# A change to a kernel

A Trainium2 kernel in raw Bass. Each change is traced through the code before it is run; then its result is given, and at the end why.

## The inputs

From the reference program:

~~~python
D_MODEL = 1024
BATCH = 1
SEQ = 1024
DEPTH = 1
GRID_W = 64
CTX_LEN = 256
MLA_HEADS = 8
QK_NOPE = 64
QK_ROPE = 32
V_HEAD = 64
Q_LORA = 384
KV_LORA = 256
Q_BLOCK = 128
ROPE_THETA = 10000.0
MLA_SCALE = (QK_NOPE + QK_ROPE) ** -0.5
M_HEADS = 4
M_DQK = 64
M_DV = 128
CHUNK = 128
N_EXPERTS = 32
TOP_K = 4
D_FF = 1024
SWIGLU_LIMIT = 7.0
SWIGLU_ALPHA = 1.702
MOE_BLOCK = 128
EPS = 1e-6
MLA_WIDTH = MLA_HEADS * V_HEAD
MLSTM_WIDTH = M_HEADS * M_DV
MIX_WIDTH = MLA_WIDTH + MLSTM_WIDTH
IN_SPLITS = (Q_LORA, KV_LORA, QK_ROPE, M_HEADS * M_DQK, M_HEADS * M_DQK, MLSTM_WIDTH, MLSTM_WIDTH, 4 * M_HEADS)
IN_WIDTH = sum(IN_SPLITS)
kernel_name = "hybrid_mla_mlstm_moe_dit_block"
_drawn_inputs = setup_inputs
def setup_inputs(seed: int = 0) -> dict:
    key = jax.random.key(seed)
    ks = jax.random.split(key, 24)
    L, D = DEPTH, D_MODEL
    nrm = lambda k, shape, scale: jax.random.normal(k, shape, jnp.float32) * scale
    gain = lambda k, shape: 1.0 + nrm(k, shape, 0.05)
    b_gates = (nrm(ks[9], (L, 4, M_HEADS), 0.3) + jnp.array([0.0, 3.0, 0.0, 3.0], jnp.float32)[None, :, None]).reshape(L, 4 * M_HEADS)
    return {
        "x": nrm(ks[0], (BATCH, SEQ, D), 1.0),
        "c": nrm(ks[1], (BATCH, D), 1.0),
        "ctx": nrm(ks[2], (BATCH, CTX_LEN, D), 1.0),
        "c_ctx": nrm(ks[3], (D,), 1.0),
        "w_mod": nrm(ks[4], (L, D, 6 * D), D ** -0.5),
        "b_mod": nrm(ks[5], (L, 6 * D), 0.01),
        "norm1_g": gain(ks[6], (L, D)),
        "w_in": nrm(ks[7], (L, D, IN_WIDTH), D ** -0.5),
        "b_gates": b_gates,
        "q_norm_g": gain(ks[8], (L, Q_LORA)),
        "w_uq": nrm(ks[10], (L, Q_LORA, MLA_HEADS * (QK_NOPE + QK_ROPE)), Q_LORA ** -0.5),
        "kv_norm_g": gain(ks[11], (L, KV_LORA)),
        "w_ukv": nrm(ks[12], (L, KV_LORA, MLA_HEADS * (QK_NOPE + V_HEAD)), KV_LORA ** -0.5),
        "m_norm_g": gain(ks[13], (L, MLSTM_WIDTH)),
        "w_out": nrm(ks[14], (L, MIX_WIDTH, D), MIX_WIDTH ** -0.5),
        "norm2_g": gain(ks[15], (L, D)),
        "router_w": nrm(ks[16], (L, D, N_EXPERTS), D ** -0.5),
        "router_b": nrm(ks[17], (L, N_EXPERTS), 0.01),
        "w_gu": nrm(ks[18], (L, N_EXPERTS, D, 2 * D_FF), D ** -0.5),
        "b_gu": nrm(ks[19], (L, N_EXPERTS, 2 * D_FF), 0.01),
        "w_down": nrm(ks[20], (L, N_EXPERTS, D_FF, D), D_FF ** -0.5),
        "b_down": nrm(ks[21], (L, N_EXPERTS, D), 0.01),
        "final_norm_g": gain(ks[22], (D,)),
    }
def setup_inputs(seed=0):
    import zlib
    import numpy as np
    out = dict(_drawn_inputs(seed))
    spreads = {}
    factors = {'q_norm_g': 6.347, 'router_b': 3.201, 'b_gu': 8.0, 'b_down': 8.0}
    for name, (base, spread) in spreads.items():
        noise = np.random.default_rng([zlib.crc32(name.encode()), seed]).standard_normal(out[name].shape)
        drawn = base * np.exp(spread * noise) if base else spread * noise
        out[name] = __import__('jax').numpy.asarray(drawn.astype(out[name].dtype))
    for name, factor in factors.items():
        out[name] = (out[name] * factor).astype(out[name].dtype)
    return out
~~~

## The kernel

This version passes the check below. Parts that the changes do not touch are left out, as marked.

~~~python
from collections import namedtuple
from contextlib import contextmanager
import numpy as np
import concourse.bass as bass
from concourse import mybir
F32 = mybir.dt.float32
F32R = mybir.dt.float32r
BF16 = mybir.dt.bfloat16
I32 = mybir.dt.int32
U32 = mybir.dt.uint32
ALU = mybir.AluOpType
ACT = mybir.ActivationFunctionType
AX = mybir.AxisListType
P = 128
D = 1024
KD = D // P
SEQ = 1024
CTX = 256
TX = SEQ // P
TC = CTX // P
NT = TC + TX
KEYS = SEQ + CTX
EPS = 1e-6
QL, KVL, NOPE, ROPE, VH, HEADS = 384, 256, 64, 32, 64, 8
MH, MQK, MV = 4, 64, 128
NE, TOPK, FF = 32, 4, 1024
# ... lines 27 to 37 left out
M_G1, M_SH2, M_SC2, M_G2 = (D * i for i in range(2, 6))
# ... lines 39 to 42 left out
    def sem(name):
        taken.append(nc.alloc_semaphore(f"{phase}_{name}"))
        return taken[-1]
# ... lines 46 to 48 left out
    def __init__(self, eng, sem, start=0):
        self.eng, self.sem, self.start, self.n = eng, sem, start, 0
    def done(self, ins):
        ins.then_inc(self.sem, 1)
        self.n += 1
        self.eng.wait_ge(self.sem, self.start + self.n)
# ... lines 55 to 60 left out
    def at(self, name, shape, dt, offset):
        return self.nc.alloc_sbuf_tensor_at(name, shape, dt, offset=offset)
    def run(self, offset, items):
        out = []
        for name, shape, dt in items:
            out.append(self.at(name, shape, dt, offset))
            size = int(np.prod(shape[1:])) * (2 if dt == BF16 else 4)
            offset += -(-size // 32) * 32
        return out, offset
# ... lines 70 to 76 left out
        s_mm, s_kept, s_t = sem("mod_rows_done"), sem("mod_rows_kept"), sem("mod_rows_transposed")
# ... lines 78 to 85 left out
        m.s_x = [sem("xtile_in0"), sem("xtile_in1")]
# ... lines 87 to 91 left out
        junk, st = m.at("junk0", [P, D], BF16, m.R1 + 32768 + 4 * KEYS + 16384), m.at("stats0", [P, 16], F32, m.R1 + 6 * 4096)
# ... lines 93 to 193 left out
def phase_projection(nc, a, m, PS):
    ROWS = 64
    QK_, KVK = QL // P, KVL // P
    NA = 2 * MH * MQK
    with semaphores(nc, "projection") as sem:
# ... lines 199 to 208 left out
        s_oh, s_ol, s_sh, s_sl = sem("ogate_weights_hi"), sem("ogate_weights_lo"), sem("sweep_hx_hi_ready"), sem("sweep_hx_lo_ready")
# ... lines 210 to 220 left out
        (wm,), end = m.run(o_lat, [("later_wmod", [P, KD, 512], F32)])
        assert end <= m.W
        (xn, bm), end = m.run(SB0 + 4608, [("xn", [P, D], F32), ("later_bmod", [P, TX, P], F32)])
# ... lines 224 to 237 left out
        (junk, st, mraw, mrow0, mrow1), end = m.run(after_hx + 8192, [
            ("junk", [P, D], BF16), ("stats", [P, 16], F32), ("later_raw", [P, P], F32),
            ("later_row0", [P, P], F32), ("later_row1", [P, P], F32)])
        assert end <= 229344
        mrow, xt = (mrow0, mrow1), (m.x0, m.x1)
        (cqn, ckvn, krn, krt, selp, kw0, kw1), end = m.run(after_hx, [
            ("cqn", [P, QL], F32), ("ckvn", [P, KVL], F32), ("krn", [P, ROPE], F32), ("krt", [P, ROPE], F32),
            ("selp", [ROWS, 4, P], F32), ("kw0", [P, MH, MQK], F32), ("kw1", [P, MH, MQK], F32)])
        assert end <= after_hx + 8192
        (gg, gab, gln, ra, rwi, rem, rm, rws, mprev, rdec, m.qcol, m.dcol), end = m.run(m.wA_at, [
            ("gates", [P, NT, P], F32), ("gab", [P, NT, 8], F32), ("gln", [P, NT, 8], F32),
            ("ra", [ROWS, KEYS], F32), ("rwi", [ROWS, KEYS], F32), ("rem", [ROWS, KEYS], F32),
            ("rm", [ROWS, KEYS], F32), ("rws", [ROWS, KEYS], F32), ("mprev", [ROWS, NT + 1], F32), ("rdec", [ROWS, NT], F32),
            ("qcol", [P, 4, NT, 8], F32), ("dcol", [P, 4, NT], F32)])
        assert end <= m.R1
        ri, rf, rb = ra, rwi, rem
        (m.mkT,), end = m.run(m.R1, [("mkT", [P, 2, SEQ], F32)])
# ... lines 255 to 261 left out
        (cst0, cst1), end = m.run(m.R1 + 5 * 4096, [("cst0", [P, 2, MV + 1], F32), ("cst1", [P, 2, MV + 1], F32)])
# ... lines 263 to 266 left out
        T = PS[:, 6:8, :].rearrange("p b n -> p (b n)")
# ... lines 268 to 282 left out
        with nc.Block() as block:
# ... lines 284 to 356 left out
                def rstd(ssq, out, n, signal):
                    chain.done(act.activation(st[:, 3:4], ssq, ACT.Ln, bias=m.eps[:, 0:1], scale=1.0 / n))
                    act.activation(out, st[:, 3:4], ACT.Exp, scale=-0.5).then_inc(signal, 1)
# ... lines 360 to 457 left out
            def _(dve):
# ... lines 459 to 589 left out
                def columns(pair):
                    dve.wait_ge(s_qc, pair + 1)
                    src = PS[:, G0:G0 + 3, :].rearrange("p b (x d r) -> p (b x) d r", d=2, r=32)
# ... lines 593 to 657 left out
            def _(pe):
                def x_transposes(t):
                    pe.wait_ge(s_xn, t + 1)
                    for k in range(KD):
                        tr = pe.transpose(T[:, k * P:(k + 1) * P], xn[:, k * P:(k + 1) * P], m.ident[:, :])
# ... lines 663 to 720 left out
                def gate_transposes():
# ... lines 722 to 724 left out
                    for t in range(NT):
                        tr = pe.transpose(rows[:, t * P:(t + 1) * P], gg[:, t, :], m.ident[:, :])
                    tr.then_inc(s_gT, 1)
                def column_transposes(pair, tiles):
# ... lines 729 to 732 left out
                    for q, r in enumerate(tiles):
                        for t in range(NT):
                            x = q * NT + t
                            tr = pe.transpose(rows[:, x * ROWS:(x + 1) * ROWS], r[:, t * P:(t + 1) * P], m.ident[0:ROWS, 0:ROWS])
                    if pair:
                        pe.wait_ge(s_cst, 3)
                        for c in range(4):
                            tr = pe.matmul(PS[:, G0 + 2, 256 + c * NT:256 + (c + 1) * NT], selp[:, c, :], rdec[:, :], start=True, stop=True)
# ... lines 741 to 787 left out
def phase_mlstm(nc, a, m, PS):
# ... lines 789 to 791 left out
    with semaphores(nc, "mlstm") as sem:
# ... lines 793 to 796 left out
        (m.hsum,), end = m.run(m.W, [("hsum", [P, TX, MH * MV], F32)])
        (ptt0, ptt1, ewt0, ewt1, qw0, qw1, other, small), end = m.run(end, [
            ("ptt0", [P, MH, P], F32), ("ptt1", [P, MH, P], F32), ("ewt0", [P, MH, P], F32), ("ewt1", [P, MH, P], F32),
            ("qw0", [P, 2, P], F32), ("qw1", [P, 2, P], F32), ("other", [P, MH * MV], F32), ("small", [P, 3, MH], F32)])
# ... lines 801 to 810 left out
        EARLY = [(wq0[:, :, 0:NOPE + ROPE], uq[:, :, 0, :]), (wk0[:, :, :], ukv[:, :, 0, 0:NOPE]),
# ... lines 812 to 823 left out
        with nc.Block() as block:
            @block.sync
            def _(sp):
                for x, i, d in STEPS[4:]:
# ... lines 828 to 830 left out
                    if x - 5 < len(EARLY):
                        dst, src = EARLY[x - 5]
# ... lines 833 to 933 left out
def phase_attention(nc, a, m, PS):
# ... lines 935 to 941 left out
    with semaphores(nc, "attention") as sem:
# ... lines 943 to 956 left out
        items, end = m.run(base, [
            ("attnT", [P, HEADS // 2, SEQ], F32), ("qTh0", [AUG, SEQ], F32R), ("qTh1", [AUG, SEQ], F32R),
            ("qTl0", [DQ, SEQ], F32R), ("qTl1", [DQ, SEQ], F32R), ("kTl1", [DQ, KEYS], F32R)])
        m.attnT, qTh0, qTh1, qTl0, qTl1, kTl1 = items
        assert end <= m.early_at
        items, end = m.run(m.early_end, [
            ("negmax", [P, NQ], F32), ("acc0", [P, HALF], F32),
            ("pairI", [P, VH], F32), ("qraw", [DQ, SEQ], F32), ("rtmp", [P, HALF], F32),
            ("msv", [P, 4, MH], F32), ("msln", [P, MH], F32)])
# ... lines 966 to 969 left out
        (kTh0, kTh1, kTl0), end = m.run(m.R1, [
            ("kTh0", [AUG, KEYS], F32R), ("kTh1", [AUG, KEYS], F32R), ("kTl0", [DQ, KEYS], F32R)])
# ... lines 972 to 982 left out
        m.out_early, m.out_early_end = m.run(o_cq, [
            ("g1bc", [P, D], F32), ("s2bc", [P, D], F32), ("sh2bc", [P, D], F32), ("n2bc", [P, D], F32),
            ("rw", [P, KD, NE], F32), ("rbbc", [P, NE], F32)])
        m.out_early = m.out_early + [m.at("ox0", [P, D], F32, base + 4 * TX * MH * MV), m.at("ox1", [P, D], F32, base + 4 * TX * MH * MV + 8192)]
        g1bc, s2bc, sh2bc, n2bc, rw, rbbc, x0, x1 = m.out_early
# ... lines 988 to 1001 left out
        with nc.Block() as block:
# ... lines 1003 to 1054 left out
            def _(act):
# ... lines 1056 to 1114 left out
                for k in range(m.W_EARLY):
                    act.activation(m.w_hi[k][:, :], m.w_out[:, k, :], ACT.Copy).then_inc(s_wh, 1)
                sums_inverse(HEADS - 1, 1)
            @block.vector
            def _(dve):
# ... lines 1120 to 1146 left out
                def max_rows(h, j, half):
                    dve.wait_ge(s_nt, 2 * h + (half + 1))
                    rows = qTh[j][DQ:AUG, half * HALF:(half + 1) * HALF].rearrange("r (c n) -> r c n", c=HQ)
                    dve.tensor_tensor(rows, PS[0:HQ, R0, 0:P].unsqueeze(1).to_broadcast([HQ, HQ, P]),
                                      m.ident[0:HQ, 0:HQ].unsqueeze(2).to_broadcast([HQ, HQ, P]), ALU.mult).then_inc(s_nr, 1)
# ... lines 1152 to 1154 left out
                def output(h, j, half):
                    dve.wait_ge(s_rc, 2 * h + (half + 1))
                    halves = m.attnT[VH * j:VH * j + VH, :, :].rearrange("p c (a n) -> p (c a) n", a=2)
# ... lines 1158 to 1161 left out
                def mixer_gate(h):
                    c, x, o = Chain(dve, s_gc, 6 * h), row_tile(m.hsum, h), row_tile(m.og, h)
                    v, r, tmp = msv[:, 0, :], msv[:, 1, :], msv[:, 3, :]
                    dve.wait_ge(s_gr, h + 1)
                    dve.tensor_scalar(v, msv[:, 2, :], 1.0 / MV, EPS, ALU.mult, ALU.add).then_inc(s_gc, 1)
                    dve.scalar_tensor_tensor(out=tmp, in0=r, scalar=-0.5, in1=r, op0=ALU.mult, op1=ALU.mult).then_inc(s_gc, 1)
# ... lines 1168 to 1223 left out
            def _(pe):
# ... lines 1225 to 1233 left out
                def project_k(h, j):
                    pe.wait_ge(s_qr, h + 1)
                    for c, (lo, w) in enumerate(((0, 512), (512, KH - 512))):
# ... lines 1237 to 1248 left out
                def scores(h, j, u):
# ... lines 1250 to 1256 left out
                    for c, (lo, w) in enumerate(CH):
                        mm = pe.matmul(PS[:, S0 + c, 0:w], qTh[j][0:DQ, u * P:(u + 1) * P], kTh[j][0:DQ, lo:lo + w], start=True, stop=True)
                    mm.then_inc(s_s, 1)
                def max_rows(h, half):
# ... lines 1261 to 1263 left out
                    pe.transpose(PS[0:HQ, R0, 0:P], negmax[:, HQ * half:HQ * half + HQ], m.ident[:, :]).then_inc(s_nt, 1)
                def key_scores(h, j, n):
                    t, q = n % NT, slice(n // NT * HALF, (n // NT + 1) * HALF)
# ... lines 1267 to 1275 left out
                    for i, (k, x, rows) in enumerate(((kTh, qTh, AUG), (kTl, qTh, DQ), (kTh, qTl, DQ))):
# ... lines 1277 to 1308 left out
                def body(h, j, more):
# ... lines 1310 to 1322 left out
                    for n, (half, which) in enumerate(todo):
# ... lines 1324 to 1335 left out
def phase_output(nc, a, m, PS):
    with semaphores(nc, "output") as sem:
        s_pad, s_bi, s_bp = sem("padding_rows_stored"), sem("expert_biases_in"), sem("expert_bias_parts")
        s_x = [sem("x_in0"), sem("x_in1")]
        s_cd, s_sel = sem("out_chain_dve"), sem("group_selector_ready")
        s_wh, s_wl = sem("w_out_hi_ready"), sem("w_out_lo_ready")
        s_tc, s_ch, s_cl = sem("mlstmT_in_psum"), sem("catT_hi_ready"), sem("catT_lo_ready")
        s_mm, s_x2 = sem("mixed_projected"), sem("residual_ready")
        s_ssq, s_xv, s_xr = sem("x2_square_sum"), sem("x2_variance"), sem("x2_rstd_raw")
        s_h2, s_th, s_tha, s_thd = sem("h2_ready"), sem("h2T_in_psum"), sem("h2T_lo_kept"), sem("h2T_hi_kept")
        s_lp, s_lpk, s_lg, s_lgd = sem("logit_parts_in_psum"), sem("logit_parts_kept"), sem("logits_in_psum"), sem("logits_kept")
# ... lines 1347 to 1352 stand in the diff
        m.s_w = [nc.alloc_semaphore(f"weights_in{c}") for c in range(NW)]
# ... lines 1354 to 1362 stand in the diff
            ("xst", [P, 8], F32)])
        h20, h21, x20, x21, junk, _, ch0, ch1, cl0, cl1, xst = items
        xt, x2, h2, catTh, catTl = (x0, x1), (x20, x21), (h20, h21), (ch0, ch1), (cl0, cl1)
        BC = 512
        (bias_f, bhi), end = m.run(end, [("bias_f", [96, 2 * FF], F32), ("bhi", [96, BC], BF16)])
        assert end <= 193440, end
        (m.bias3, m.logits), end = m.run(BIAS_AT, [("bias3", [96, 2 * FF], BF16), ("logits", [P, TX, NE], F32)])
# ... lines 1370 to 1373 left out
        m.oh = m.at("oh", [P, TX * TOPK, NE], F32, 193440)
        (m.mask, m.ixf, lanes), end = m.run(205472 + 5 * 4096, [("mask", [P, TX, NE], F32), ("ixf", [P, TX, TOPK], F32), ("lanes", [P, NE], F32)])
        assert end <= 229344
        bdn, g2rows = bias_f[0:NE, 0:D], bias_f[0:NE, D:2 * D]
        xsrc = a["x"].rearrange("b (t p) d -> (b t) p d", p=P)
        acc = a["acc"].rearrange("(t p) d -> t p d", p=P)
        h2d = a["h2"].rearrange("(t p) d -> t p d", p=P)
# ... lines 1381 to 1386 stand in the diff
                sp.wait_ge(s_z, 1)
                for t in range(TX, TX + 2):
                    sp.dma_start(acc[t], junk[:, :]).then_inc(s_pad, 16)
                    sp.dma_start(h2d[t], junk[:, :]).then_inc(s_pad, 16)
                for t in range(TX):
                    j = t % 2
                    if t == TX - 1:
                        sp.wait_ge(s_mm, TX)
                        sp.dma_start(m.grid[:, :], a["grid"][:, 0:GRID_W]).then_inc(m.s_grid, 16)
                        m.load_weights(sp, 0, 0, m.s_w[0])
                    sp.wait_ge(s_x2, t + 1)
                    if t + 2 < TX:
                        sp.dma_start(xt[j][:, :], xsrc[t + 2]).then_inc(s_x[j], 16)
                    sp.dma_start(acc[t], x2[j][:, :]).then_inc(s_sx[j], 16)
                    if t == 3:
                        sp.wait_ge(s_bp, 28)
                        sp.dma_start(bdn, a["b_down"].rearrange("l e n -> (l e) n")).then_inc(s_di, 16)
                        sp.dma_start(g2rows, a["mod"][0:1, M_G2:M_G2 + D].to_broadcast([NE, D])).then_inc(s_di, 16)
# ... lines 1405 to 1410 left out
                    sp.wait_ge(s_h2, t + 1)
                    sp.dma_start(h2d[t], h2[j][:, :]).then_inc(s_sh[j], 16)
            @block.gpsimd
            def _(pool):
                c = Chain(pool, s_bp)
                pool.memset(junk[:, :], 0.0).then_inc(s_z, 1)
                pool.wait_ge(s_z, 1)
                for g in range(4):
                    pool.tensor_copy(selg[32 * g:32 * g + NE, :], m.ident[32 * g:32 * g + NE, 32 * g:32 * g + NE]).then_inc(s_sel, 1)
                    pool.wait_ge(s_sel, g + 1)
                pool.wait_ge(s_bi, 48)
                for lo in range(0, 2 * FF, BC):
                    cols = slice(lo, lo + BC)
                    c.done(pool.tensor_copy(bhi[:, :], bias_f[:, cols]))
                    c.done(pool.tensor_copy(m.bias3[0:32, cols], bhi[0:32, :]))
                    c.done(pool.tensor_tensor(bias_f[:, cols], bias_f[:, cols], bhi[:, :], ALU.subtract))
                    c.done(pool.tensor_copy(bhi[:, :], bias_f[:, cols]))
                    c.done(pool.tensor_copy(m.bias3[32:64, cols], bhi[32:64, :]))
                    c.done(pool.tensor_tensor(bias_f[:, cols], bias_f[:, cols], bhi[:, :], ALU.subtract))
# ... lines 1430 to 1435 stand in the diff
                def cat_hi(t, j):
                    act.activation(catTh[j][:, 0:4, :], m.attnT[:, :, t * P:(t + 1) * P], ACT.Copy)
                    act.wait_ge(s_tc, t + 1)
# ... lines 1439 to 1450 stand in the diff
                    act.activation(xst[:, 2:3], xst[:, 3:4], ACT.Exp, scale=-0.5).then_inc(s_xr, 1)
                cat_hi(0, 0)
                for k in range(m.W_EARLY, KD):
                    act.activation(whi[k][:, :], m.w_out[:, k, :], ACT.Copy).then_inc(s_wh, 1)
# ... lines 1455 to 1468 stand in the diff
                def newton(v, r, tmp):
# ... lines 1470 to 1476 stand in the diff
                    for k in range(4):
# ... lines 1478 to 1492 stand in the diff
                    ch.done(dve.max_index(out=m.ix[:, t, :], in_max=m.mx[:, t, :], in_values=m.logits[:, t, :]))
                    if t == 0:
                        dve.wait_ge(s_ln32, 16)
                    ch.done(dve.tensor_copy(m.ixf[:, t, :], m.ix[:, t, 0:TOPK]))
                    js = slice(TOPK * t, TOPK * t + TOPK)
                    ch.done(dve.tensor_tensor(m.oh[:, js, :], lanes.rearrange("p (o e) -> p o e", o=1).to_broadcast([P, TOPK, NE]),
                                              m.ixf[:, t, :].unsqueeze(2).to_broadcast([P, TOPK, NE]), ALU.is_equal))
                    dve.tensor_reduce(m.mask[:, t, :], m.oh[:, js, :].rearrange("p k e -> p e k"), AX.X, ALU.add)
                ch = Chain(dve, s_ohc)
                def residual(t, j):
                    dve.wait_ge(s_mm, t + 1)
                    if t >= 2:
                        dve.wait_ge(s_x[j], 8 * (t - j))
                        dve.wait_ge(s_sx[j], 8 * (t - j))
                        dve.wait_ge(s_sh[j], 8 * (t - j))
# ... lines 1508 to 1539 stand in the diff
            def _(pe):
                def mlstm_transposes(t):
                    if t > 0:
                        pe.wait_ge(s_ch, t)
                        pe.wait_ge(s_cl, t)
# ... lines 1545 to 1581 stand in the diff
                    pe.wait_ge(s_ch, t + 1)
# ... lines 1583 to 1604 stand in the diff
NWIDE0 = N192 + 2
N32 = NWIDE0 + 3
C_ONE, NS = 3 * NPAIR, 30
NBLK = C_ONE + NX + NS
GRID_W = 256
G_CAP, G_COL, G_VISIT, G_KEY = 139, 140, 141, 144
# ... lines 1611 to 1613 left out
def visit_plan():
# ... lines 1615 to 1621 left out
    for r, place in enumerate(wide + mixed + alone + full + narrow + least + [(192, 0, 0)]):
        cap[r], col[r], visit[r] = place
    return cap, col, visit
def expert_weights(a, m):
    w, end = m.run(SB0 + 4608, [(f"w{c}", [P, 2048], F32) for c in range(NW)])
# ... lines 1627 to 1629 left out
    def load(sp, e, c, signal):
        if c < 8:
            for g in range(2):
                src = gu_src[e, c // 4][:, 2 * (c % 4):2 * (c % 4) + 2, g, :]
                sp.dma_start(wv[c][:, :, g, :], src).then_inc(signal, 16)
        else:
            src = dn_src[e][:, 2 * (c - 8):2 * (c - 8) + 2, :]
            sp.dma_start(w[c].rearrange("p (k n) -> p k n", k=2), src).then_inc(signal, 16)
    return w, end, load
def phase_route(nc, a, m, PS):
    TK = TX * TOPK
    with semaphores(nc, "route") as sem:
# ... lines 1642 to 1655 left out
        items, end = m.run(m.after_grid, [
            ("ones", [P, P], F32), ("upper", [P, P], F32),
            ("gt", [P, TX, TOPK], F32), ("gsum", [P, TX], F32),
            ("ohc", [P, TK, NE], F32), ("resets", [P, NE, TX], F32), ("gpair", [P, TX, 2, NE], F32),
            ("rank", [P, TX, NE], F32), ("tot", [P, NE, TX], F32), ("over", [P, TX, NE], F32),
            ("nb", [P, NE], F32), ("b1", [P, NE], F32), ("b0", [P, NE], F32), ("code", [P, TK], F32),
            ("codei", [P, TK], I32), ("coli", [P, TK], I32), ("lanei", [P, TK], I32),
            ("colf", [P, TK], F32), ("lanef", [P, TK], F32)])
        first_sel = m.at("first_sel", [P, 2, TX, P], BF16, end + 8 * TX * P)
        more, end = m.run(end, [
            ("rowsel", [P, TK, P], F32), ("colsel", [P, TK, NBLK], F32), ("pairs", [P, TK, 2, NBLK], F32),
            ("b1d", [NE, NE], F32), ("b1c", [NE, 1], F32), ("cmpT", [NE, NS], F32), ("nbi", [P, NE], I32), ("ohg", [P, TK, NE], F32),
            ("blk", [P, NE + NS], F32), ("tokf", [P, NBLK], F32), ("empty", [P, NBLK], F32),
            ("zeros", [P, NE], F32), ("key", [P, NE], F32), ("above", [P, NE, NE], F32), ("place", [P, NE], F32),
            ("plan", [NE, 2, NE], F32), ("expm", [NE, NE], F32), ("expr", [NE, 1], F32), ("visitm", [NE, NE], F32),
# ... lines 1671 to 1677 left out
        m.gT = m.at("gT", [P, TX, P], F32, BIAS_AT)
        m.E = slice(96, 96 + NE)
        (m.tokens, m.gates, m.table, m.esel), m.free = m.run(TABLES_AT, [
            ("tokens", [P, NBLK], I32), ("gates", [P, NBLK], F32), ("table", [P, NE + NS + 1], I32), ("esel", [96, NE + NS], BF16)])
        m.gmat = m.at("gmat", [P, TX, NE], F32, m.free)
        assert m.free + 4 * TX * NE <= HIDDEN_AT
        m.xg = [m.at("xg0", [P, D], F32, HIDDEN_AT + 16384), m.at("xg1", [P, D], F32, BIAS_AT - 4096)]
# ... lines 1685 to 1688 left out
        with nc.Block() as block:
# ... lines 1690 to 1697 left out
            def _(pool):
                gs = gt.rearrange("p t k -> p (t k)")
                pool.wait_ge(s_gs, 1)
                pool.tensor_tensor(ohg[:, :, :], oh[:, :, :], gs.unsqueeze(2).to_broadcast([P, TK, NE]), ALU.mult).then_inc(s_ohg, 1)
# ... lines 1702 to 1704 left out
                pool.tensor_tensor(first_of[:, :], tok1, tok1[:, 0:1].to_broadcast([P, TX]), ALU.subtract).then_inc(s_fn, 1)
                pool.tensor_tensor(first_no[:, :, 0], mask[:, :, 0], lane.to_broadcast([P, TX]), ALU.mult).then_inc(s_fn, 1)
# ... lines 1707 to 1716 left out
                for p in range(2):
                    pool.indirect_dma_start(out=m.xg[p][:, :], out_offset=None, in_=a["h2"],
                                            in_offset=bass.IndirectOffsetOnAxis(ap=first_tok[:, p:p + 1], axis=0)).then_inc(m.s_first, 16)
                for c in range(TX // CH):
                    n, js = TOPK * CH, slice(TOPK * CH * c, TOPK * CH * (c + 1))
                    pool.wait_ge(s_cs, c + 1)
                    pool.tensor_tensor(pairs[:, js, 1, :], colsel[:, js, :], gs[:, js].unsqueeze(2).to_broadcast([P, n, NBLK]), ALU.mult).then_inc(s_pair, 1)
            @block.scalar
            def _(act):
# ... lines 1726 to 1728 left out
                for c in range(2):
                    for t in range(TX):
                        ins = act.activation(first_sq[:, c, t, :], iota, ACT.Square, scale=-1.0, bias=first_at[:, c, t:t + 1])
# ... lines 1732 to 1736 left out
                act.activation(m.gT[m.E, :, :].rearrange("p t n -> p (t n)"), PS[m.E, 4:6, :].rearrange("p b n -> p (b n)"), ACT.Copy)
                for t in range(TX):
                    js = slice(TOPK * t, TOPK * t + TOPK)
                    act.wait_ge(s_cs, t // CH + 1)
                    act.activation(pairs[:, js, 0, :], colsel[:, js, :], ACT.Copy, scale=tok1[:, t:t + 1]).then_inc(s_tp, 1)
# ... lines 1742 to 1772 left out
            def _(dve):
# ... lines 1774 to 1786 left out
                dve.tensor_tensor(gt[:, :, :], gt[:, :, :], bc(gsum[:, :].unsqueeze(2), [P, TX, TOPK]), ALU.mult).then_inc(s_gs, 1)
# ... lines 1788 to 1830 left out
                for c in range(TX // CH):
# ... lines 1832 to 1836 left out
                    dve.tensor_tensor(colsel[:, js, :], bc(grid[:, 0:NBLK].unsqueeze(1), [P, n, NBLK]),
                                      bc(colf[:, js].unsqueeze(2), [P, n, NBLK]), ALU.is_equal).then_inc(s_cs, 1)
                    dve.tensor_tensor(rowsel[:, js, :], bc(iota.unsqueeze(1), [P, n, P]), bc(lanef[:, js].unsqueeze(2), [P, n, P]), ALU.is_equal).then_inc(s_mask, 1)
# ... lines 1840 to 1865 left out
def phase_experts(nc, a, m, PS):
# ... lines 1867 to 1870 left out
    with semaphores(nc, "experts") as sem:
# ... lines 1872 to 1875 left out
        s_sel, s_g, s_sg, s_gc = sem("selector_ready"), sem("gate_clamped"), sem("silu_ready"), sem("gate_column_ready")
# ... lines 1877 to 1880 left out
        items, end = m.run(SB0 + 4608 + NW * 8192, [(f"wh{c}", [P, 2048], F32R) for c in range(SLOTS)] + [(f"wl{c}", [P, 2048], F32R) for c in range(SLOTS)])
        wh, wl = items[:SLOTS], items[SLOTS:]
        x_at = end
        (xTh0, xTh1, xTl0, xTl1, hid0, hid1, y1), end = m.run(x_at, [
            ("xTh0", [P, KD, P], F32R), ("xTh1", [P, KD, P], F32R), ("xTl0", [P, KD, P], F32R), ("xTl1", [P, KD, P], F32R),
            ("hid0", [P, H], F32), ("hid1", [P, H], F32), ("y1", [P, D], F32)])
        assert end <= BIAS_AT - 4096
        xTr = [m.at(f"xTr{p}", [P, KD, P // 2], F32, x_at + 4096 * p) for p in range(2)]
        (hTh0, hTh1, hTl0, hTl1), end = m.run(HIDDEN_AT, [
            ("hTh0", [P, KD, P], F32R), ("hTh1", [P, KD, P], F32R), ("hTl0", [P, KD, P], F32R), ("hTl1", [P, KD, P], F32R)])
# ... lines 1891 to 1893 left out
        (sel, idxg0, idxg1, idxs0, idxs1, gcol0, gcol1, epsf), end = m.run(m.free, [
            ("sel", [96, P], BF16), ("idxg0", [P, 1], I32), ("idxg1", [P, 1], I32), ("idxs0", [P, 1], I32), ("idxs1", [P, 1], I32),
            ("gcol0", [P, 1], F32), ("gcol1", [P, 1], F32), ("epsf", [P, 1], F32)])
# ... lines 1897 to 1940 left out
        with nc.Block() as block:
            @block.sync
            def _(sp):
# ... lines 1944 to 1988 left out
                for g in range(4):
                    src = a["acc"][2 * g * P:2 * (g + 1) * P, :].rearrange("(t p) d -> p t d", p=P)
# ... lines 1991 to 2252 left out
            def _(act):
                n1 = last_block(act)
                def rows_kept(half, parts, banks, which):
                    act.wait_ge(s_tp, which)
                    for part in sorted(parts, key=lambda part: not part.tiles):
                        p, ks = part.n, slice(4 * half, 4 * half + 4)
# ... lines 2259 to 2262 left out
                def hidden_kept(half, parts, which):
                    act.wait_ge(s_tp, which)
                    for part in sorted(parts, key=lambda part: not part.tiles):
                        p, bank, ks = part.n, part.upper if half else part.lower, slice(4 * half, 4 * half + 4)
# ... lines 2267 to 2350 left out
                def squares(t):
                    act.wait_ge(s_sum, t + 1)
                    act.activation(sqj[:, :], rows[:, t, :], ACT.Square, accum_out=ss[:, t:t + 1]).then_inc(s_ss, 1)
                def rstd(t):
                    col = slice(t, t + 1)
                    act.wait_ge(s_ss, t + 1)
                    act.activation(lg[:, col], ss[:, col], ACT.Ln, bias=epsf[:, 0:1], scale=1.0 / D).then_inc(s_ln, 1)
                    act.activation(var[:, col], ss[:, col], ACT.Identity, bias=epsf[:, 0:1], scale=1.0 / D).then_inc(s_v, 1)
                    act.wait_ge(s_ln, t + 1)
                    act.activation(rs[:, col], lg[:, col], ACT.Exp, scale=-0.5).then_inc(s_r, 1)
# ... lines 2361 to 2365 left out
            def _(dve):
                n1 = last_block(dve)
                def turn_kept(dst, half, parts, banks, which, scale=1.0):
                    hi, lo = dst
                    raw = sum(part.tiles > 0 for part in parts)
                    for part in parts:
                        p, ks = part.n, slice(4 * half, 4 * half + 4)
# ... lines 2373 to 2565 left out
def build_program(nc, a, last=9):
    m = Memory(nc)
    RELEASED.clear()
    a["mod"] = nc.dram_tensor("mod_dram", (1, 6 * D), F32).ap()
    a["acc"] = nc.dram_tensor("acc_dram", (SEQ + 2 * P, D), F32).ap()
    a["rowm"] = nc.dram_tensor("rowm_dram", (NT, 2, MH * P), F32).ap()
    a["roww"] = nc.dram_tensor("roww_dram", (NT, 2, 2, 2 * P), F32).ap()
    a["h2"] = nc.dram_tensor("h2_dram", (SEQ + 2 * P, D), F32).ap()
# ... lines 2574 to 2638 left out
~~~

## The check

Each version is built for the chip and then run in the instruction-level simulator with its race detector on. The run must end, and the outputs must be finite and agree with the reference within bounds. A version can fail by a data race, a semaphore race, a deadlock, NaN or inf, wrong values, a read of memory that it has not written, or a refusal by the build. The simulator fills memory that was never written with NaN and refuses most reads of bytes that still belong to an earlier tile. The race detector takes semaphore waits and drains, with what follows from them, as order. Queue order serves between TensorE's matmuls and transposes, except in the row-tile case below; on another engine it does not order a compute instruction's write after an earlier compute instruction's read, whatever the distance. It also counts as data races, when nothing orders them, two engines on one PSUM bank and 32-partition quadrant, reads included; two matmuls from different row tiles of one tiling mode into one bank and quadrant; and two Pool instructions in which different Q7 cores both read or both write the same 16 partitions, the cores being counted from each operand's start partition. A wait on an engine's compute instruction covers its earlier compute instructions. Most reads of SBUF or PSUM bytes last written under another tensor's name are refused, padding included.

## Change 1, to the kernel above

~~~diff
--- before.py
+++ after.py
@@ -1347,6 +1347,9 @@
         s_sx, s_sh = [[nc.alloc_semaphore(f"{n}_stored{j}") for j in range(2)] for n in ("x2", "h2")]
         s_z, s_ln = sem("zero_rows_set"), sem("x2_log_ready")
         s_di, s_ds = sem("down_biases_in"), sem("down_biases_scaled")
+        s_nc, s_nct, s_rw, s_fc = sem("norm_rows_in"), sem("norm_columns_in_psum"), sem("router_weights_scaled"), sem("fixed_logits_in_psum")
+        s_mmh, s_x2h, s_thh = sem("last_first_half_projected"), sem("last_first_half_residual"), sem("last_first_half_in_psum")
+        s_rs, s_sqh = sem("x2_rstd_ready"), sem("last_half_squares_added")
         m.s_bdn = nc.alloc_semaphore("scaled_down_biases_stored")
         s_mx, s_ln32, s_ohc = sem("top_values_ready"), sem("expert_numbers_in"), sem("one_hot_chain")
         m.s_grid = nc.alloc_semaphore("index_constants_in")
@@ -1354,9 +1357,11 @@
         m.s_rows = s_sx + s_sh
         g1bc, s2bc, sh2bc, n2bc, rw, rbbc, x0, x1 = m.out_early
         whi, wlo = m.w_hi, m.w_lo
-        (selg, part), end = m.run(m.out_early_end, [("selg", [P, NE], F32), ("part", [P, P], F32)])
+        (selg, part, ncol, nrow, rsd), end = m.run(m.out_early_end, [
+            ("selg", [P, NE], F32), ("part", [P, P], F32), ("ncol", [P, 3, KD], F32), ("nrow", [3 * KD, P], F32), ("rsd", [P, TX], F32)])
         assert end <= m.W
-        h2T = m.at("h2T", [P, KD, P], F32, m.W + 8 * TX * MH * MV + 4096)
+        x2T = m.at("x2T", [P, KD, P], F32, m.W + 8 * TX * MH * MV + 4096)
+        shiftc = m.at("shiftc", [P, KD, P], F32, m.W + 8 * TX * MH * MV + 4096)
         items, end = m.run(m.W + 8 * TX * MH * MV + 12288, [
             ("h20", [P, D], F32), ("h21", [P, D], F32), ("x20", [P, D], F32), ("x21", [P, D], F32), ("junk2", [P, D], F32), ("beside", [P, 56], F32),
             ("catTh0", [P, KD, P], F32R), ("catTh1", [P, KD, P], F32R), ("catTl0", [P, KD, P], F32R), ("catTl1", [P, KD, P], F32R),
@@ -1381,6 +1386,8 @@
         with nc.Block() as block:
             @block.sync
             def _(sp):
+                for i, src in enumerate((a["mod"][0:1, M_SC2:M_SC2 + D], a["norm2_g"], a["mod"][0:1, M_SH2:M_SH2 + D])):
+                    sp.dma_start(nrow[KD * i:KD * i + KD, :], src.rearrange("l (k p) -> (l k) p", p=P)).then_inc(s_nc, 16)
                 for g in range(3):
                     sp.dma_start(bias_f[32 * g:32 * g + 32, :], a["b_gu"].rearrange("l e n -> (l e) n")).then_inc(s_bi, 16)
                 sp.dma_start(lanes[:, :], a["grid"][:, 0:NE]).then_inc(s_ln32, 16)
@@ -1430,6 +1437,14 @@
                     c.done(pool.tensor_copy(m.bias3[64:96, cols], bias_f[64:96, cols]))
                 pool.wait_ge(s_di, 32)
                 pool.tensor_tensor(bdn, bdn, g2rows, ALU.mult).then_inc(s_ds, 1)
+                t, j = TX - 1, (TX - 1) % 2
+                pool.wait_ge(s_rs, TX)
+                pool.wait_ge(s_sh[j], 8 * (t - j))
+                pool.tensor_scalar(h2[j][:, :], x2[j][:, :], rsd[:, t:t + 1], None, ALU.mult).then_inc(s_sel, 1)
+                pool.wait_ge(s_sel, 5)
+                pool.tensor_tensor(h2[j][:, :], h2[j][:, :], s2bc[:, :], ALU.mult).then_inc(s_sel, 1)
+                pool.wait_ge(s_sel, 6)
+                pool.tensor_tensor(h2[j][:, :], h2[j][:, :], sh2bc[:, :], ALU.add).then_inc(s_h2, 1)
             @block.scalar
             def _(act):
                 act.preload_act_table_set("natural_log_exp_and_others")
@@ -1439,12 +1454,18 @@
                     for k in range(4):
                         ins = act.activation(catTh[j][:, 4 + k, :], PS[:, 7, k * P:(k + 1) * P], ACT.Copy, scale=m.cols[:, R_MN + k:R_MN + k + 1])
                     ins.then_inc(s_ch, 1)
-                def h2t(t):
-                    act.wait_ge(s_th, t + 1)
-                    act.activation(h2T[:, 0:4, :], PS[:, 4, :].rearrange("p (k n) -> p k n", k=4), ACT.Copy).then_inc(s_tha, 1)
-                def square(t, j):
-                    act.wait_ge(s_x2, t + 1)
-                    act.activation(junk[:, :], x2[j][:, :], ACT.Square, accum_out=xst[:, 0:1]).then_inc(s_ssq, 1)
+                def x2t(t):
+                    act.wait_ge(s_th, t + 1) if t < TX - 1 else act.wait_ge(s_thh, 1)
+                    act.activation(x2T[:, 0:4, :], PS[:, 4, :].rearrange("p (k n) -> p k n", k=4), ACT.Copy).then_inc(s_tha, 1)
+                def squares(t, j):
+                    if t == TX - 1:
+                        act.activation(junk[:, 0:512], x2[j][:, 0:512], ACT.Square, accum_out=xst[:, 5:6]).then_inc(s_sqh, 1)
+                        act.wait_ge(s_x2, t + 1)
+                        act.activation(junk[:, 512:], x2[j][:, 512:], ACT.Square, accum_out=xst[:, 0:1]).then_inc(s_ssq, 1)
+                    else:
+                        act.wait_ge(s_x2, t + 1)
+                        act.activation(junk[:, :], x2[j][:, :], ACT.Square, accum_out=xst[:, 0:1]).then_inc(s_ssq, 1)
+                def rstd(t):
                     act.wait_ge(s_xv, t + 1)
                     act.activation(xst[:, 3:4], xst[:, 1:2], ACT.Ln).then_inc(s_ln, 1)
                     act.wait_ge(s_ln, t + 1)
@@ -1455,14 +1476,19 @@
                 act.wait_ge(s_pad, 64)
                 for t in range(TX + 1):
                     j = t % 2
-                    if t >= 1:
-                        square(t - 1, 1 - j)
+                    if t == TX:
+                        act.wait_ge(s_x2h, 1)
+                        x2t(t - 1)
+                        squares(t - 1, 1 - j)
+                    elif t >= 1:
+                        squares(t - 1, 1 - j)
+                        x2t(t - 1)
                     if t + 1 < TX:
                         if t >= 1:
                             act.wait_ge(s_mm, t)
                         cat_hi(t + 1, 1 - j)
                     if t >= 1:
-                        h2t(t - 1)
+                        rstd(t - 1)
             @block.vector
             def _(dve):
                 c = Chain(dve, s_cd)
@@ -1470,7 +1496,6 @@
                     c.done(dve.tensor_tensor(tmp, r, r, ALU.mult))
                     c.done(dve.tensor_tensor(tmp, tmp, v, ALU.mult))
                     c.done(dve.tensor_scalar(tmp, tmp, -0.5, 1.5, ALU.mult, ALU.add))
-                    c.done(dve.tensor_tensor(r, r, tmp, ALU.mult))
                 def cat_lo(t, j):
                     dve.wait_ge(s_ch, t + 1)
                     dve.tensor_tensor(catTl[j][:, 0:4, :], m.attnT[:, :, t * P:(t + 1) * P], catTh[j][:, 0:4, :].bitcast(F32), ALU.subtract)
@@ -1478,15 +1503,16 @@
                         ins = dve.scalar_tensor_tensor(out=catTl[j][:, 4 + k, :], in0=PS[:, 7, k * P:(k + 1) * P], scalar=m.cols[:, R_MN + k:R_MN + k + 1],
                                                        in1=catTh[j][:, 4 + k, :].bitcast(F32), op0=ALU.mult, op1=ALU.subtract)
                     ins.then_inc(s_cl, 1)
-                def h2t(t):
+                def x2t(t):
                     dve.wait_ge(s_th, t + 1)
-                    dve.tensor_copy(h2T[:, 4:8, :], PS[:, 5, :].rearrange("p (k n) -> p k n", k=4)).then_inc(s_thd, 1)
+                    dve.tensor_copy(x2T[:, 4:8, :], PS[:, 5, :].rearrange("p (k n) -> p k n", k=4)).then_inc(s_thd, 1)
                 def parts(t):
                     dve.wait_ge(s_lp, t + 1)
                     dve.tensor_copy(part[:, :], PS[:, 6, 0:P]).then_inc(s_lpk, 1)
                 def logits(t):
                     dve.wait_ge(s_lg, t + 1)
-                    dve.tensor_tensor(m.logits[:, t, :], PS[:, 6, P:P + NE], rbbc[:, :], ALU.add).then_inc(s_lgd, 1)
+                    dve.scalar_tensor_tensor(out=m.logits[:, t, :], in0=PS[:, 6, P:P + NE], scalar=rsd[:, t:t + 1], in1=rbbc[:, :],
+                                             op0=ALU.mult, op1=ALU.add).then_inc(s_lgd, 1)
                     dve.wait_ge(s_lgd, t + 1)
                     dve.max(out=m.mx[:, t, :], in_=m.logits[:, t, :]).then_inc(s_mx, 1)
                     dve.wait_ge(s_mx, t + 1)
@@ -1508,32 +1534,60 @@
                     ps = PS[:, 2 * j:2 * j + 2, :].rearrange("p b n -> p (b n)")
                     c.done(dve.tensor_tensor(x2[j][:, :], ps, g1bc[:, :], ALU.mult))
                     dve.tensor_tensor(x2[j][:, :], x2[j][:, :], xt[j][:, :], ALU.add).then_inc(s_x2, 1)
-                def second_norm(t, j):
+                def last_residual(half):
+                    t, j, cols = TX - 1, (TX - 1) % 2, slice(512 * half, 512 * half + 512)
+                    if half:
+                        dve.wait_ge(s_mm, t + 1)
+                    else:
+                        dve.wait_ge(s_mmh, 1)
+                        dve.wait_ge(s_x[j], 8 * (t - j))
+                        dve.wait_ge(s_sx[j], 8 * (t - j))
+                    c.done(dve.tensor_tensor(x2[j][:, cols], PS[:, 2 * j + half, :], g1bc[:, cols], ALU.mult))
+                    dve.tensor_tensor(x2[j][:, cols], x2[j][:, cols], xt[j][:, cols], ALU.add).then_inc(s_x2 if half else s_x2h, 1)
+                def rstd(t):
                     dve.wait_ge(s_ssq, t + 1)
+                    if t == TX - 1:
+                        dve.wait_ge(s_sqh, 1)
+                        c.done(dve.tensor_tensor(xst[:, 0:1], xst[:, 0:1], xst[:, 5:6], ALU.add))
                     dve.tensor_scalar(xst[:, 1:2], xst[:, 0:1], 1.0 / D, EPS, ALU.mult, ALU.add).then_inc(s_xv, 1)
                     dve.wait_ge(s_xr, t + 1)
                     newton(xst[:, 1:2], xst[:, 2:3], xst[:, 4:5])
-                    c.done(dve.scalar_tensor_tensor(out=h2[j][:, :], in0=x2[j][:, :], scalar=xst[:, 2:3], in1=s2bc[:, :], op0=ALU.mult, op1=ALU.mult))
+                    dve.tensor_tensor(rsd[:, t:t + 1], xst[:, 2:3], xst[:, 4:5], ALU.mult).then_inc(s_rs, 1)
+                    dve.wait_ge(s_rs, t + 1)
+                def second_norm(t, j):
+                    rstd(t)
+                    c.done(dve.scalar_tensor_tensor(out=h2[j][:, :], in0=x2[j][:, :], scalar=rsd[:, t:t + 1], in1=s2bc[:, :], op0=ALU.mult, op1=ALU.mult))
                     dve.tensor_tensor(h2[j][:, :], h2[j][:, :], sh2bc[:, :], ALU.add).then_inc(s_h2, 1)
+                def router_constants():
+                    dve.wait_ge(s_nct, 1)
+                    c.done(dve.tensor_copy(ncol.rearrange("p i k -> p (i k)"), PS[:, 6, 3 * P:3 * P + 3 * KD]))
+                    dve.tensor_copy(shiftc[:, :, :], ncol[:, 2, :].unsqueeze(2).to_broadcast([P, KD, P])).then_inc(s_rw, 1)
+                    c.done(dve.scalar_tensor_tensor(out=ncol[:, 0, :], in0=ncol[:, 0, :], scalar=1.0, in1=ncol[:, 1, :], op0=ALU.add, op1=ALU.mult))
+                    dve.wait_ge(s_fc, 1)
+                    dve.tensor_tensor(rbbc[:, :], rbbc[:, :], PS[:, 6, 2 * P:2 * P + NE], ALU.add)
+                    dve.tensor_tensor(rw[:, :, :], rw[:, :, :], ncol[:, 0, :].unsqueeze(2).to_broadcast([P, KD, NE]), ALU.mult).then_inc(s_rw, 1)
                 cat_lo(0, 0)
                 for k in range(m.W_EARLY, KD):
                     dve.wait_ge(s_wh, k - m.W_EARLY + 1)
                     dve.tensor_tensor(wlo[:, k, :], m.w_out[:, k, :], whi[k][:, :].bitcast(F32), ALU.subtract).then_inc(s_wl, 1)
                 c.done(dve.scalar_tensor_tensor(out=s2bc[:, :], in0=s2bc[:, :], scalar=1.0, in1=n2bc[:, :], op0=ALU.add, op1=ALU.mult))
-                for t in range(TX + 1):
+                for t in range(TX):
                     j = t % 2
+                    if t == 0:
+                        router_constants()
                     if t >= 1:
                         residual(t - 1, 1 - j)
-                    if t >= 2:
-                        parts(t - 2)
-                    if t >= 1:
-                        second_norm(t - 1, 1 - j)
-                    if t >= 2:
-                        logits(t - 2)
+                        x2t(t - 1)
                     if t + 1 < TX:
                         cat_lo(t + 1, 1 - j)
                     if t >= 1:
-                        h2t(t - 1)
+                        parts(t - 1)
+                        second_norm(t - 1, 1 - j)
+                        logits(t - 1)
+                last_residual(0)
+                last_residual(1)
+                x2t(TX - 1)
+                rstd(TX - 1)
                 parts(TX - 1)
                 logits(TX - 1)
             @block.tensor
@@ -1545,37 +1599,55 @@
                     for k in range(4):
                         tr = pe.transpose(PS[:, 7, k * P:(k + 1) * P], m.hsum[:, t, k * P:(k + 1) * P], m.ident[:, :])
                     tr.then_inc(s_tc, 1)
-                def project(t, j, k):
+                def project(t, j, k, halves=(0, 1)):
                     if t == 0 and k >= m.W_EARLY:
                         pe.wait_ge(s_wl, k - m.W_EARLY + 1)
-                    for n in range(2):
+                    for n in halves:
                         cols = slice(512 * n, 512 * n + 512)
                         for i, (x, w) in enumerate(((catTh, whi[k][:, cols]), (catTl, whi[k][:, cols]), (catTh, wlo[:, k, cols]))):
                             mm = pe.matmul(PS[:, 2 * j + n, :], x[j][:, k, :], w, start=(k == 0 and i == 0), stop=(k == KD - 1 and i == 2))
                     return mm
-                def h2_transposes(t, j):
-                    pe.wait_ge(s_h2, t + 1)
+                def x2_transposes(t, ready, ks, signal):
+                    pe.wait_ge(*ready)
                     if t > 0:
                         pe.wait_ge(s_tha, t)
                         pe.wait_ge(s_thd, t)
                         pe.wait_ge(s_lp, t)
-                    for k in range(KD):
-                        tr = pe.transpose(PS[:, 4 + k // 4, (k % 4) * P:(k % 4 + 1) * P], h2[j][:, k * P:(k + 1) * P], m.ident[:, :])
-                    tr.then_inc(s_th, 1)
+                    for k in ks:
+                        tr = pe.transpose(PS[:, 4 + k // 4, (k % 4) * P:(k % 4 + 1) * P], x2[t % 2][:, k * P:(k + 1) * P], m.ident[:, :])
+                    tr.then_inc(signal, 1)
                 def logit_parts(t):
                     pe.wait_ge(s_tha, t + 1)
                     pe.wait_ge(s_thd, t + 1)
                     if t == 0:
                         pe.wait_ge(s_sel, 4)
+                        pe.wait_ge(s_rw, 2)
                     else:
                         pe.wait_ge(s_lgd, t)
                     for k in range(KD):
                         g = k % 4
-                        mm = pe.matmul(PS[32 * g:32 * g + NE, 6, 0:P], rw[:, k, :], h2T[:, k, :], start=(k < 4), stop=(k >= 4))
+                        mm = pe.matmul(PS[32 * g:32 * g + NE, 6, 0:P], rw[:, k, :], x2T[:, k, :], start=(k < 4), stop=(k >= 4))
                     mm.then_inc(s_lp, 1)
                 def logits(t):
                     pe.wait_ge(s_lpk, t + 1)
                     pe.matmul(PS[:, 6, P:P + NE], part[:, :], selg[:, :], start=True, stop=True).then_inc(s_lg, 1)
+                def fixed_logits():
+                    pe.wait_ge(s_rw, 1)
+                    for k in range(KD):
+                        mm = pe.matmul(PS[:, 6, 2 * P:2 * P + NE], shiftc[:, k, :], rw[:, k, :], start=(k == 0), stop=(k == KD - 1))
+                    mm.then_inc(s_fc, 1)
+                def norm_columns():
+                    pe.wait_ge(s_nc, 48)
+                    pe.transpose(PS[:, 6, 3 * P:3 * P + 3 * KD], nrow[:, :], m.ident[0:3 * KD, 0:3 * KD]).then_inc(s_nct, 1)
+                def beside(t, k):
+                    if t and k == 3:
+                        x2_transposes(t - 1, (s_x2, t), range(KD), s_th)
+                    if k == 5 and t + 1 < TX:
+                        mlstm_transposes(t + 1)
+                    if t and k == 6:
+                        logit_parts(t - 1)
+                    if t and k == 7:
+                        logits(t - 1)
                 mlstm_transposes(0)
                 for t in range(TX):
                     j = t % 2
@@ -1583,22 +1655,28 @@
                     pe.wait_ge(s_cl, t + 1)
                     if t >= 2:
                         pe.wait_ge(s_x2, t - 1)
-                    for k in range(KD):
-                        if t >= 2 and k == 1:
-                            logit_parts(t - 2)
-                        if t >= 2 and k == 4:
-                            logits(t - 2)
-                        if t + 1 < TX and k == 5:
-                            mlstm_transposes(t + 1)
-                        mm = project(t, j, k)
-                    mm.then_inc(s_mm, 1)
-                    if t >= 1:
-                        h2_transposes(t - 1, 1 - j)
-                logit_parts(TX - 2)
-                logits(TX - 2)
-                h2_transposes(TX - 1, 1)
-                logit_parts(TX - 1)
-                logits(TX - 1)
+                    if t + 1 < TX:
+                        for k in range(KD):
+                            if t == 0 and k == 1:
+                                norm_columns()
+                            if t == 0 and k == 5:
+                                fixed_logits()
+                            beside(t, k)
+                            mm = project(t, j, k)
+                        mm.then_inc(s_mm, 1)
+                t, j = TX - 1, (TX - 1) % 2
+                for k in range(KD):
+                    beside(t, k)
+                    mm = project(t, j, k, (0,))
+                mm.then_inc(s_mmh, 1)
+                for k in range(KD):
+                    if k == 6:
+                        x2_transposes(t, (s_x2h, 1), range(4), s_thh)
+                    mm = project(t, j, k, (1,))
+                mm.then_inc(s_mm, 1)
+                x2_transposes(t, (s_x2, TX), range(4, KD), s_th)
+                logit_parts(t)
+                logits(t)
 NW = 12
 NPAIR, NBIG, NX = 14, 8, 4
 N192, NV = NPAIR - NBIG, 2 * NPAIR
~~~

### Trace

1. Hunks in order.
- Semaphores `s_nc` to `s_sqh` are added.
- `ncol`, `nrow` and `rsd` follow `part`; `h2T` becomes `x2T`, with `shiftc` at the same offset.
- SP loads three rows into `nrow`.
- Pool makes the last `h2`.
- ACT: `h2t` becomes `x2t`, `square` is split into `squares` and `rstd`, and the loop is reordered.
- DVE: `newton` loses its last multiply; logits are scaled by `rsd`; `last_residual`, `rstd` and `router_constants` are new; the loop is reordered.
- PE: raw x2 is transposed; `fixed_logits`, `norm_columns` and `beside` are new; the last tile is projected in halves.

2. Arithmetic. The old logits were ((x2·r)(1+sc)g + sh)·rw + rb. The new ones are r·(x2·rw′) + (sh·rw + rb), with rw′ = rw(1+sc)g. `nrow` rows 0–7 hold scale, 8–15 gain, 16–23 shift; transposed, `ncol[p,i,k]` is element k·128+p, which fits `rw[:, k, :]`. `fixed_logits` multiplies the broadcast shift by unscaled `rw`, and `rw` is scaled only after `dve.wait_ge(s_fc, 1)`. `newton` leaves 1.5−0.5vr² in `xst[:,4:5]`, and `rsd` = r times that. The two forms agree.

3. Setup order. SP increments `s_nc` to 48, and PE waits for the full 48. The transpose has 24 input partitions, a 24×24 identity and fp32 output in bank 6, columns 384–407. DVE copies after `s_nct`, waits through the chain, writes `shiftc`, and `s_rw` becomes 1. PE's next bank-6 write, `fixed_logits` at columns 256–287, waits for that 1, so the copy has finished. DVE then reads bank 6 into `rbbc` after `s_fc`. The next PE write there, `logit_parts(0)`, waits `s_rw` 2, signalled by an instruction after the `rbbc` one. DVE's later `rbbc` read waits `s_lg`, reached only through that wait. No collision.

4. Could t=0 lock up? DVE runs `cat_lo(0,0)`, all `wlo` work, the `s2bc` line, then `router_constants`. PE meets `norm_columns` at k=1 and `fixed_logits` at k=5; the `s_wl` increments it needs come earlier on DVE. After `fixed_logits`, PE runs `mlstm_transposes(1)`, allowing ACT `cat_hi(1)` and DVE `cat_lo(1)`. The cycle opens at `s_rw` 1.

5. Shared bytes of `shiftc` and `x2T`: 8·128·4 = 4096 in each. PE reads `shiftc` in `fixed_logits`; ACT and DVE write `x2T[:,0:4]` and `[:,4:8]` after `s_th` 1, whose transposes come later on PE, so the wait covers the read. Both halves are rewritten before `logit_parts(0)` reads them, behind `s_tha` 1 and `s_thd` 1. The last writer therefore has the reader's name. The old `h2T` was first written later, so an early tenant is a question. DVE reaches `shiftc` after every `wlo` subtraction and every awaited `whi` copy; the allocations of `w_out` and `wlo` are left out.

6. Trip t=1. PE passes `s_ch` 2 and `s_cl` 2. At k=3 it waits `s_x2` 1 from `residual(0)`, which needs `s_mm` 1; then `s_th` is 1. DVE `x2t(0)` proceeds, then `cat_lo(2)` wants `s_ch` 3. ACT does `squares(0)`, `x2t(0)`, waits `s_mm` 1, then `cat_hi(2)` wants `s_tc` 3, issued by PE at k=5. PE k=6 needs `s_tha` 1, `s_thd` 1, `s_sel` 4 and `s_rw` 2. DVE `parts(0)` gives `s_lpk` 1 for k=7. DVE `second_norm(0)` wants `s_xr` 1, which ACT gives after `cat_hi(2)`. Every wait has an earlier supplier.

7. Middle trip, t=4. PE waits `s_x2` 3 (residual 2 has left banks 0–1). Transposes of tile 3 wait `s_tha`, `s_thd` and `s_lp` at 3, protecting banks 4–5 and `x2T`. `logit_parts(3)` waits `s_lgd` 3, protecting bank 6. Rewriting `x2[1]` in `residual(3)` follows DVE's own `x2t(1)` (PE read), `s_ssq` 2 (ACT read) and `s_sx[1]` 16. `h2[1]` is held by `s_sh[1]` 16. `catTl[1]` for tile 5 is written after `residual(3)` waited `s_mm` 4. `part` is rewritten after the previous `s_lg`.

8. Statistics cells. `xst[:,0:1]`: ACT's next square follows its `s_xv` wait. `xst[:,2:3]`: ACT rewrites it after the next `s_xv`, which DVE issues after `dve.wait_ge(s_rs, t + 1)`; that wait also frees `xst[:,4:5]`. The final addition into `xst[:,0:1]` follows `s_ssq` 8 and `s_sqh` 1. Column 5 is inside `[P, 8]`.

9. Last tile, t=7, j=1. The first half accumulates in bank 2 and signals `s_mmh`; `beside` finishes tile 6. DVE leaves trip 7 after `logits(6)`, then `last_residual(0)` reads bank 2 while PE fills bank 3. Its `s_x[1]` and `s_sx[1]` waits are 48: three transfers, for tiles 3, 5 and 7 in x and for tiles 1, 3 and 5 in stores. At k=6 PE waits `s_x2h` 1, `s_tha` 7, `s_thd` 7 and `s_lp` 7, all already obtainable, and transposes into bank 4. ACT reads bank 4 after `s_thh` while PE may write bank 5, a different bank. After `s_mm` 8, `last_residual(1)` gives `s_x2` 8; the upper transposes give `s_th` 8. Counts reach `s_tha` 8, `s_thd` 8, and `logit_parts(7)` runs.

10. Can the new Pool work race? It waits `s_rs` 8, covering DVE's x2 writes, `s2bc`, and tile 6's `s_h2` increment. Hence `s_h2` reaches 7 from DVE alone before Pool's eighth, so two producers do not create a semaphore race. `s_sh[1]` 48 covers the store of tile 5's `h2[1]`. Waits `s_sel` 5 and 6 separate the dependent operations; PE's `s_sel` 4 is met by the first four only. All operands are SBUF starting at partition 0, so core *k* keeps its own 16 partitions, as the Trainium skill's GPSIMD page lays out. SP cannot block this: tile 5's `h2`, whose store Pool waits for, is DVE's.

11. Operands and space. `rbbc` addition and scaled logits each take one PSUM input, the limit on the Trainium skill's PSUM page. SBUF inputs start in quadrant 0. Growth below `m.W` is 96+512+32 = 640 bytes; the base offset is left out. SP's weight load still waits `s_mm` 8, after both halves, and `g1bc` was read after that point before too.

12. Weighing: no certain fault was found, and no possible race stayed open. The riskiest new access is the `x2T` overwrite of `shiftc`, closed by `act.wait_ge(s_th, t + 1)` behind PE's earlier `fixed_logits`. The remaining doubt is placement in left-out lines. The forecast is that the version passes.

Verdict before the run: it passes the check (chance of passing: 84 in 100).

### Result

The version passed the check.

## Why change 1 passed

A near version deadlocked:

~~~text
DeadlockException: Deadlock detected!
simulate(): machine quiescent with 30 timeline(s) still parked — deadlock:
  core 0 I-7251: parked on SemWait { wait: SyncWait { sync_type: semaphore, id: 117, ant_name: Some("output_h2_ready"), wait_mode: sem_ge_imm, wait_value: Some(1), wait_reg: None }, receive_overhead_ns: 0 }
  core 0 I-7368: parked on SemWait { wait: SyncWait { sync_type: semaphore, id: 131, ant_name: Some("output_down_biases_in"), wait_mode: sem_ge_imm, wait_value: Some(32), wait_reg: None }, receive_overhead_ns: 35 }
[cut]
~~~

From that version to this one:

~~~diff
--- before.py
+++ after.py
@@ -1458,5 +1458,5 @@
                     act.wait_ge(s_th, t + 1) if t < TX - 1 else act.wait_ge(s_thh, 1)
                     act.activation(x2T[:, 0:4, :], PS[:, 4, :].rearrange("p (k n) -> p k n", k=4), ACT.Copy).then_inc(s_tha, 1)
-                def square(t, j):
+                def squares(t, j):
                     if t == TX - 1:
                         act.activation(junk[:, 0:512], x2[j][:, 0:512], ACT.Square, accum_out=xst[:, 5:6]).then_inc(s_sqh, 1)
@@ -1466,4 +1466,5 @@
                         act.wait_ge(s_x2, t + 1)
                         act.activation(junk[:, :], x2[j][:, :], ACT.Square, accum_out=xst[:, 0:1]).then_inc(s_ssq, 1)
+                def rstd(t):
                     act.wait_ge(s_xv, t + 1)
                     act.activation(xst[:, 3:4], xst[:, 1:2], ACT.Ln).then_inc(s_ln, 1)
@@ -1479,12 +1480,14 @@
                         act.wait_ge(s_x2h, 1)
                         x2t(t - 1)
-                    if t >= 1:
-                        square(t - 1, 1 - j)
+                        squares(t - 1, 1 - j)
+                    elif t >= 1:
+                        squares(t - 1, 1 - j)
+                        x2t(t - 1)
                     if t + 1 < TX:
                         if t >= 1:
                             act.wait_ge(s_mm, t)
                         cat_hi(t + 1, 1 - j)
-                    if 1 <= t < TX:
-                        x2t(t - 1)
+                    if t >= 1:
+                        rstd(t - 1)
             @block.vector
             def _(dve):
~~~

The easiest place to break is the circle between ScalarE and VectorE at the second trip. VectorE runs `cat_lo(t + 1, 1 - j)` before `second_norm(t - 1, 1 - j)`. `cat_lo(2, 0)` needs `s_ch` 3 from ScalarE's `cat_hi(2, 0)`, and only the later `rstd(0)` on VectorE gives `s_xv` 1.

In the near version ScalarE's `square` went straight on to `act.wait_ge(s_xv, t + 1)` ahead of `cat_hi`. ScalarE then waits for `s_xv` 1 and VectorE for `s_ch` 3, for ever. Also, `x2t(0)` stood after `cat_hi`.

The passing version separates `def rstd(t):` and calls it after `cat_hi(t + 1, 1 - j)`, with `x2t(t - 1)` right after `squares(t - 1, 1 - j)`. `s_ch` 3 therefore comes without `s_xv`.

The two printed waits are likely victims: SP waits for `output_h2_ready` 1, which `second_norm(0, 0)` would give, and Pool for `output_down_biases_in` 32, whose loads SP issues only at `t == 3`. The message as cut does not name the pair at the root.

The deciding rule comes from the code: an engine passes its waits in program order, so each increment must be reachable without a later one on the same queue. The quiescence message agrees.

The trace in hindsight. The forecast was right. Step 6 decided it: it runs ScalarE as "`squares(0)`, `x2t(0)`, waits `s_mm` 1, then `cat_hi(2)`" and places `s_xr` after `cat_hi(2)`, which is the order the near version lacked. It does not spell out the circle that a different order would close.

The recounted 640 bytes, 48 on `s_x[1]`, `s_sx[1]` and `s_sh[1]`, and 16 in `residual(3)` all hold. Steps 5 and 11 left placement to unprinted lines (`w_out`, `wlo`, the base offset). The pass settles those for the check; no chip run is shown. Step 12 named the `x2T` overwrite as the riskiest access; the printed near version broke at the order of waits on ScalarE instead.

To carry over. When a change reorders helper functions on two engines, run one middle trip and list each engine's waits in order; a helper that signals and then waits for an answer must not stand ahead of work that the answering engine needs first.
